# A change to a kernel

A Trainium2 kernel in Tile for eight cores. Each change is traced through the code before it is run; then its result is given, and at the end why.

## The inputs

From the reference program:

~~~python
D_MODEL = 1024
BATCH = 1
SEQ = 512
DEPTH = 1
HEAD_DIM = 64
SB_HEADS = 8
SW_HEADS = 8
SW_KV_HEADS = 2
SW_GROUP = SW_HEADS // SW_KV_HEADS
WINDOW = 128
BLOCK = 128
D_FF = 4 * D_MODEL
PLE_DIM = 256
N_BUCKETS = 32
MAX_DISTANCE = 128
EPS = 1e-6
SB_W = SB_HEADS * HEAD_DIM
SW_QW = SW_HEADS * HEAD_DIM
SW_KVW = SW_KV_HEADS * HEAD_DIM
IN_COLS = 3 * SB_W + SW_QW + 2 * SW_KVW + 2 * D_MODEL
kernel_name = "stick_breaking_swa_sink_hybrid_block"
_first_inputs = setup_float32
_narrow_inputs = setup_float32
_drawn_inputs = setup_float32
def setup_float32(seed: int = 0) -> dict:
    key = jax.random.key(0)
    ks = jax.random.split(key, 20)
    f32 = jnp.float32
    def nrm(k, shape, fan_in):
        return jax.random.normal(k, shape, f32) * (fan_in ** -0.5)
    return {
        "x": jax.random.normal(ks[0], (BATCH, SEQ, D_MODEL), f32),
        "p": jax.random.normal(ks[1], (DEPTH, BATCH, SEQ, PLE_DIM), f32),
        "w_in": nrm(ks[2], (DEPTH, D_MODEL, IN_COLS), D_MODEL),
        "w_up_a": nrm(ks[3], (DEPTH, SB_W, D_MODEL), SB_W),
        "w_up_b": nrm(ks[4], (DEPTH, SW_QW, D_MODEL), SW_QW),
        "w_o": nrm(ks[5], (DEPTH, D_MODEL, D_MODEL), D_MODEL),
        "w_ff1": nrm(ks[6], (DEPTH, D_MODEL, D_FF), D_MODEL),
        "w_ff2": nrm(ks[7], (DEPTH, D_FF, D_MODEL), D_FF),
        "w_pe": nrm(ks[8], (DEPTH, PLE_DIM, D_MODEL), PLE_DIM),
        "w_pg": nrm(ks[9], (DEPTH, D_MODEL, D_MODEL), D_MODEL),
        "g_mix": 1.0 + 0.01 * jax.random.normal(ks[10], (DEPTH, D_MODEL), f32),
        "g_mlp": 1.0 + 0.01 * jax.random.normal(ks[11], (DEPTH, D_MODEL), f32),
        "g_pe": 1.0 + 0.01 * jax.random.normal(ks[12], (DEPTH, D_MODEL), f32),
        "g_final": 1.0 + 0.01 * jax.random.normal(ks[13], (D_MODEL,), f32),
        "sinks": 0.5 * jax.random.normal(ks[14], (DEPTH, SW_HEADS), f32),
        "rel_bias": 0.5 * jax.random.normal(ks[15], (N_BUCKETS, SW_HEADS), f32),
    }
def setup_float32(seed=0):
    import zlib
    import numpy as np
    out = dict(_first_inputs(seed))
    spreads = {}
    factors = {}
    for name, (base, spread) in spreads.items():
        noise = np.random.default_rng([zlib.crc32(name.encode()), seed]).standard_normal(out[name].shape)
        drawn = base * np.exp(spread * noise) if base else spread * noise
        out[name] = __import__('jax').numpy.asarray(drawn.astype(out[name].dtype))
    for name, factor in factors.items():
        out[name] = (out[name] * factor).astype(out[name].dtype)
    return out
def setup_float32(seed=0):
    out = dict(_narrow_inputs(seed))
    wider = {'g_mix': 12.0, 'g_mlp': 7.61, 'g_pe': 12.0, 'g_final': 6.2, 'sinks': 12.0}
    for name, times in wider.items():
        mean = out[name].mean()
        out[name] = (mean + times * (out[name] - mean)).astype(out[name].dtype)
    return out
def setup_float32(seed=0):
    import zlib
    import numpy as np
    out = dict(_drawn_inputs(seed))
    spreads = {}
    factors = {'g_pe': 3.916}
    for name, (base, spread) in spreads.items():
        noise = np.random.default_rng([zlib.crc32(name.encode()), seed]).standard_normal(out[name].shape)
        drawn = base * np.exp(spread * noise) if base else spread * noise
        out[name] = __import__('jax').numpy.asarray(drawn.astype(out[name].dtype))
    for name, factor in factors.items():
        out[name] = (out[name] * factor).astype(out[name].dtype)
    return out
def setup_inputs():
    return {k: jnp.asarray(v).astype(jnp.bfloat16) for k, v in setup_float32(0).items()}
~~~

## The kernel

This version passes the check below.

~~~python
import math
import numpy as np
import ml_dtypes
from concourse import mybir
import concourse.bass as bass
from concourse.replica_groups import get_cc_xor_peer_info
BF = mybir.dt.bfloat16
F32 = mybir.dt.float32
ACT = mybir.ActivationFunctionType
ALU = mybir.AluOpType
ALLC = ("core_a", "core_b", "hbm")
NEG = -1e30
EPS = 1e-6
def input_shard_spec():
    return {
        "p": (None, None, ALLC, None),
        "w_ff1": (None, None, ALLC),
        "w_ff2": (None, ALLC, None),
        "sinks": (None, ALLC),
        "rel_bias": (None, ALLC),
    }
def _bucket_table():
    d = np.arange(128)
    df = np.maximum(d, 1).astype(np.float32)
    large = 16 + (np.log(df / np.float32(16)) / np.float32(math.log(8.0)) * np.float32(16)).astype(np.int32)
    large = np.minimum(large, 31)
    return np.where(d < 16, d, large)
def _consts():
    b = _bucket_table()
    c = np.zeros((33, 384), np.float32)
    for u in range(384):
        d = 255 - u
        if 0 <= d < 128:
            c[b[d], u] = 1.0
        else:
            c[32, u] = NEG
    return c
def kernel(tc, ins, outs):
    nc = tc.nc
    G = [list(range(8))]
    cst = _consts()
    cst_d = nc.inline_tensor(cst.astype(ml_dtypes.bfloat16))
    x_in = ins["x"][0]
    w_in = ins["w_in"][0].rearrange("(k p) n -> p k n", p=128)
    with (
        tc.sbuf_pool(name="sb", bufs=1) as sb,
        tc.tile_pool(name="dr", bufs=1, space=bass.MemoryType.DRAM) as dr,
        tc.psum_pool(name="psA", bufs=1) as psp,
    ):
        def ps(shape, bank, dt=F32, nm="ps"):
            return psp.tile(shape, dt, name=nm, tag=f"bank{bank}")
        g_send = [sb.tile([128, 8, 64], BF, name=f"g_send{m}") for m in range(2)]
        g_recv = [sb.tile([128, 8, 64], BF, name=f"g_recv{m}") for m in range(2)]
        o_send = sb.tile([128, 8, 64], BF, name="o_send")
        o_recv = sb.tile([128, 8, 64], BF, name="o_recv")
        NAG = 4
        h_send = [sb.tile([128, 2, 64], BF, name=f"h_send{j}") for j in range(NAG)]
        h_recv = [sb.tile([128, 8, 2, 64], BF, name=f"h_recv{j}") for j in range(NAG)]
        RSP = ((0, 0, 4), (0, 4, 4), (1, 0, 4), (1, 4, 2), (1, 6, 2))
        r_send = [sb.tile([128, 8, n, 32], BF, name=f"r_send{j}") for j, (_, _, n) in enumerate(RSP)]
        r_recv = [sb.tile([128, 8, n, 32], BF, name=f"r_recv{j}") for j, (_, _, n) in enumerate(RSP)]
        f_recv = [sb.tile([128, 8, 256], BF, name=f"f_recv{j}") for j in range(4)]
        shared = [*g_recv, o_recv, *h_recv, *r_recv, *f_recv]
        with tc.collective(replica_groups=G, shared_outs=[t[:] for t in shared], sems=16) as cc:
            sem_g0, sem_g1, sem_o, *rest = cc.sems
            sem_h, sem_r, sem_f = rest[0:4], rest[4:9], rest[9:13]
            ms = tc.manual_schedule(engines={mybir.EngineType.PE, mybir.EngineType.Activation, mybir.EngineType.DVE, mybir.EngineType.SP, mybir.EngineType.Pool})
            ms.__enter__()
            junk = sb.tile([128, 512], BF, name="junk")
            nc.vector.memset(junk[:], 0.0)
            dmy = sb.tile([128, 1], F32, name="dmy")
            nc.vector.memset(dmy[:], 0.0)
            wp = ps([128, 512], 0, nm="wp")
            def warm(n, c=512):
                for _ in range(n):
                    nc.tensor.matmul(wp[:, 0:c], junk[:, 0:128], junk[:, 0:c], start=True, stop=True)
            xt = [sb.tile([128, 1024], BF, name=f"x{t}") for t in range(4)]
            cb = sb.tile([33, 384], BF, name="cb")
            gm8 = sb.tile([8, 128], BF, name="gm8")
            g16 = sb.tile([24, 128], BF, name="g16")
            rel4 = sb.tile([33, 1], BF, name="rel4")
            snk1 = sb.tile([1, 1], BF, name="snk1")
            wqk = sb.tile([128, 8, 256], BF, name="wqk")
            wv = sb.tile([128, 8, 128], BF, name="wv")
            wg = sb.tile([128, 8, 256], BF, name="wg")
            rb_ = ins["rel_bias"][:]
            nc.scalar.dma_start(out=gm8[:], in_=ins["g_mix"][0].rearrange("(k p) -> k p", p=128))
            nc.scalar.dma_start(out=xt[2][:], in_=x_in[256:384, :])
            nc.scalar.activation(dmy[:], dmy[:], ACT.Softplus)
            def load_x(t):
                nc.sync.dma_start(out=xt[t][:], in_=x_in[t * 128:(t + 1) * 128, :])
            load_x(0)
            load_x(1)
            pid = nc.sync.partition_id()
            grp = pid // 4
            nc.sync.dma_start(out=wqk[:, :, 128:192], in_=w_in[:, :, bass.ds(pid * 64 + 512, 64)])
            nc.sync.dma_start(out=wqk[:, :, 192:256], in_=w_in[:, :, bass.ds(grp * 64 + 2048, 64)])
            load_x(3)
            nc.sync.dma_start(out=wqk[:, :, 0:64], in_=w_in[:, :, bass.ds(pid * 64, 64)])
            nc.sync.dma_start(out=wqk[:, :, 64:128], in_=w_in[:, :, bass.ds(pid * 64 + 1536, 64)])
            nc.sync.dma_start(out=wg[:], in_=w_in[:, :, bass.ds(pid * 256 + 2304, 256)])
            line = sb.tile([1, 384], BF, name="line")
            bias = sb.tile([128, 256], BF, name="bias")
            def affine(t, pat, cm, base, op, fill):
                nc.gpsimd.affine_select(out=t, in_=t, compare_op=op, fill=fill, base=base, pattern=pat, channel_multiplier=cm)
            identt = sb.tile([128, 128], BF, name="identt")
            nc.gpsimd.memset(identt[:], 0.0)
            affine(identt[:], [[-1, 128]], 1, 0, ALU.not_equal, 1.0)
            ident = identt[:]
            identf = sb.tile([128, 128], F32, name="identf")
            hm = sb.tile([128, 1], F32, name="hm")
            epsc = sb.tile([128, 1], F32, name="epsc")
            nc.gpsimd.memset(epsc[:], EPS)
            nc.gpsimd.memset(hm[:], -0.5)
            fold = sb.tile([128, 128], F32, name="fold")
            ones = sb.tile([128, 128], BF, name="ones")
            msk = sb.tile([128, 128], BF, name="msk")
            tri = sb.tile([128, 128], BF, name="tri")
            negs = sb.tile([128, 128], BF, name="negs")
            nc.gpsimd.dma_start(out=rel4[0:32], in_=rb_)
            nc.gpsimd.dma_start(out=cb[:], in_=cst_d[:])
            nc.gpsimd.memset(rel4[32:33], 1.0)
            nc.gpsimd.memset(ones[:], 1.0)
            flip = sb.tile([128, 128], BF, name="flip")
            def pool_consts():
                nc.gpsimd.memset(msk[:], 0.0)
                affine(msk[:], [[1, 128]], -1, 0, ALU.is_gt, NEG)
                nc.gpsimd.memset(tri[:], -1.0)
                affine(tri[:], [[-1, 128]], 1, 0, ALU.is_ge, 0.0)
                nc.gpsimd.memset(negs[:], -1.0)
                nc.gpsimd.memset(flip[:], 0.0)
                affine(flip[:], [[1, 128]], 1, -127, ALU.not_equal, 1.0)
            def pool_late():
                nc.gpsimd.tensor_copy(identf[:], ident)
                nc.gpsimd.memset(fold[:], 0.0)
                for b in (0, 32, -32, 64, -64, 96, -96):
                    affine(fold[:], [[-1, 128]], 1, b, ALU.not_equal, 1.0)
            def rsqrt_col(dst, ss, n, tagn):
                mean = sb.tile([n, 1], F32, name="mean" + tagn)
                nc.vector.tensor_scalar(mean[:], ss, 1.0 / 1024, EPS, ALU.mult, ALU.add)
                nc.gpsimd.tensor_tensor(dst, mean[:], hm[0:n], ALU.pow)
            gv4 = sb.tile([128, 32], F32, name="gv4")
            hT = sb.tile([128, 8, 512], BF, name="hT")
            ss0 = sb.tile([128, 4], F32, name="ss0")
            r0 = sb.tile([128, 4], F32, name="r0")
            mean0 = sb.tile([128, 4], F32, name="mean0")
            sq0 = sb.tile([128, 1024], BF, name="sq0")
            qT = sb.tile([128, 512], BF, name="qT")
            kT = sb.tile([128, 512], BF, name="kT")
            dg0 = [sb.tile([128, 128], BF, name=f"dg0{t}") for t in range(4)]
            gvp0 = ps([128, 8], 1, BF, nm="gvp0")
            kp = ps([128, 512], 7, nm="kp")
            qp = ps([128, 384], 6, nm="qp")
            tps = [[ps([128, 4, 128], 2 + 2 * (t % 2) + hf, nm=f"tp{t}") for hf in range(2)] for t in range(4)]
            def cs(t, n=1):
                return slice(t * 128, (t + n) * 128)
            def square(t):
                nc.scalar.activation(sq0[:], xt[t][:], ACT.Square, accum_out=ss0[:, t:t + 1])
                nc.gpsimd.tensor_scalar(mean0[:, t:t + 1], ss0[:, t:t + 1], 1.0 / 1024, EPS, ALU.mult, ALU.add)
                nc.gpsimd.tensor_tensor(r0[:, t:t + 1], mean0[:, t:t + 1], hm[:], ALU.pow)
            def diag(t):
                nc.vector.tensor_scalar(dg0[t][:], ident, r0[:, t:t + 1], None, ALU.mult)
            def transp(t):
                for k in range(8):
                    nc.tensor.matmul(tps[t][k // 4][:, k % 4, :], xt[t][:, cs(k)], ident, start=True, stop=True, skip_group_check=True)
            def evac(t, hf):
                h4 = slice(hf * 4, hf * 4 + 4)
                nc.vector.tensor_tensor(hT[:, h4, cs(t)], tps[t][hf][:], gv4[:, h4].unsqueeze(2).to_broadcast([128, 4, 128]), ALU.mult)
            def evac_act(t, hf):
                for k in range(4):
                    kk = hf * 4 + k
                    nc.scalar.mul(hT[:, kk, cs(t)], tps[t][hf][:, k, :], gv4[:, kk:kk + 1])
            def proj(dst, w, t, o=None, ks=range(8)):
                o = t if o is None else o
                for k in ks:
                    nc.tensor.matmul(dst[:, cs(o)], w[:, k], hT[:, k, cs(t)], start=(k == 0), stop=(k == 7), skip_group_check=True)
            for t in range(3):
                square(t)
            wq_, wk_ = wqk[:, :, 0:128], wqk[:, :, 128:256]
            rb = sb.tile([128, 512], BF, name="rb")
            hTs = sb.tile([128, 8, 512], BF, name="hTs")
            def scale_h(eng, k):
                eng.tensor_tensor(hTs[:, k], hT[:, k], rb[:], ALU.mult)
            warm(6)
            nc.tensor.transpose(gvp0[:, 0:8], gm8[:], ident[0:8, 0:8])
            nc.vector.tensor_copy(gv4[:, 0:8], gvp0[:, 0:8])
            transp(0)
            evac(0, 0)
            evac(0, 1)
            transp(1)
            lp = ps([1, 384], 1, nm="lp")
            nc.tensor.matmul(lp[:], rel4[:], cb[:], start=True, stop=True)
            evac(1, 0)
            evac(1, 1)
            transp(2)
            evac(2, 0)
            evac_act(2, 1)
            square(3)
            nc.scalar.copy(line[:], lp[:])
            pool_consts()
            for t in range(3):
                diag(t)
            nc.sync.dma_start(out=wv[:, :, 0:64], in_=w_in[:, :, bass.ds(pid * 64 + 1024, 64)])
            nc.sync.dma_start(out=wv[:, :, 64:128], in_=w_in[:, :, bass.ds(grp * 64 + 2176, 64)])
            nc.sync.dma_start(out=snk1[:], in_=ins["sinks"][:])
            l_ = line[:]
            nc.sync.dma_start(out=bias[:], in_=bass.AP(tensor=l_.tensor, offset=l_.offset, ap=[list(l_.ap[0]), [1, 128], [1, 256]]))
            wab = sb.tile([128, 8, 1024], BF, name="wab")
            for ab, nm_ in enumerate(("w_up_a", "w_up_b")):
                wu = ins[nm_][0]
                if ab == 1:
                    nc.sync.dma_start(out=g16[0:8], in_=ins["g_mlp"][0].rearrange("(k p) -> k p", p=128))
                    nc.sync.dma_start(out=g16[8:16], in_=ins["g_pe"][0].rearrange("(k p) -> k p", p=128))
                    nc.sync.dma_start(out=g16[16:24], in_=ins["g_final"][:].rearrange("(k p) -> k p", p=128))
                for i in range(4):
                    nc.sync.dma_start(out=wab[:, 4 * ab + i, :], in_=bass.AP(tensor=wu.tensor, offset=wu.offset + i * 16 * 1024, ap=[[64 * 1024, 8], [1024, 16], [1, 1024]]))
            xo = sb.tile([64, 1024], BF, name="xo")
            wo = sb.tile([128, 8, 1024], BF, name="wo")
            wo_d = ins["w_o"][0].rearrange("(k p) n -> p k n", p=128)
            nc.sync.dma_start(out=wo[:, 0:4:2], in_=wo_d[:, 0:4:2])
            nc.sync.dma_start(out=wo[:, 4:8:2], in_=wo_d[:, 4:8:2])
            nc.sync.dma_start(out=wo[:, 1], in_=wo_d[:, 1])
            nc.sync.dma_start(out=wo[:, 3], in_=wo_d[:, 3])
            pt = sb.tile([64, 256], BF, name="pt")
            wpe = sb.tile([128, 2, 1024], BF, name="wpe")
            proj(kp, wk_, 0)
            proj(kp, wk_, 1, ks=range(4))
            transp(3)
            evac(3, 0)
            evac(3, 1)
            diag(3)
            proj(kp, wk_, 1, ks=range(4, 8))
            proj(kp, wk_, 2)
            rbp = ps([128, 384], 2, nm="rbp")
            rbp3 = ps([128, 128], 1, nm="rbp3")
            for t in range(3):
                nc.tensor.matmul(rbp[:, cs(t)], ones[:], dg0[t][:], start=True, stop=True, skip_group_check=True)
            nc.scalar.copy(rb[:, 0:384], rbp[:])
            proj(qp, wq_, 0)
            proj(kp, wk_, 3)
            nc.tensor.matmul(rbp3[:], ones[:], dg0[3][:], start=True, stop=True, skip_group_check=True)
            nc.scalar.copy(rb[:, 384:512], rbp3[:])
            proj(qp, wq_, 1)
            proj(qp, wq_, 2)
            q3p = ps([128, 128], 0, nm="q3p")
            proj(q3p, wq_, 3, 0)
            nc.vector.tensor_tensor(kT[:], kp[:], rb[:], ALU.mult)
            for k in range(6, 8):
                scale_h(nc.gpsimd, k)
            pool_late()
            scale_h(nc.vector, 0)
            nc.vector.scalar_tensor_tensor(qT[:, 0:384], qp[:], 0.125, rb[:, 0:384], ALU.mult, ALU.mult)
            nc.vector.scalar_tensor_tensor(qT[:, 384:512], q3p[:], 0.125, rb[:, 384:512], ALU.mult, ALU.mult)
            for k in range(1, 6):
                scale_h(nc.vector, k)
            vt = sb.tile([128, 4, 128], BF, name="vt")
            vp = ps([128, 4, 128], 0, nm="vp")
            def value(t):
                for k in range(8):
                    nc.tensor.matmul(vp[:, t, :], hTs[:, k, cs(t)], wv[:, k, :], start=(k == 0), stop=(k == 7), skip_group_check=True)
            z = [ps([128, 512 - 128 * s], 2 + s, nm=f"z{s}") for s in range(4)]
            sc = [ps([128, 2, 256], 6 + j, nm=f"sc{j}") for j in range(2)]
            def sc_v(n):
                return sc[n // 2][:, n % 2, 128 if n == 0 else 0:256]
            for s in range(4):
                nc.tensor.matmul(z[s][:], kT[0:64, cs(s)], qT[0:64, s * 128:512], start=True, stop=False, skip_group_check=True)
                lo = 128 if s == 0 else 0
                nc.tensor.matmul(sc_v(s), qT[64:128, cs(s)], kT[64:128, (s - 1) * 128 + lo:(s + 1) * 128], start=(s % 2 == 0), stop=False, skip_group_check=True)
            skp = ps([128, 1], 1, nm="skp")
            snk = sb.tile([128, 1], F32, name="snk")
            for s in range(4):
                nc.tensor.matmul(z[s][:, 0:128], ident, msk[:], start=False, stop=True, skip_group_check=True)
            for n in range(4):
                lo = 128 if n == 0 else 0
                nc.tensor.matmul(sc_v(n), flip[:], bias[:, lo:256], start=False, stop=True, skip_group_check=True)
            nc.tensor.matmul(skp[:], ones[0:1, :], snk1[:], start=True, stop=True)
            for t in range(2):
                value(t)
            spt = [sb.tile([128, 512 - 128 * s], BF, name=f"sp{s}") for s in range(4)]
            for s in range(4):
                nc.scalar.activation(spt[s][:], z[s][:], ACT.Softplus)
            mx = sb.tile([128, 4], F32, name="mx")
            nc.vector.reduce_max(mx[:, 0:1], sc[0][:, 0, 128:256], axis=mybir.AxisListType.X)
            nc.vector.reduce_max(mx[:, 1:2], sc[0][:, 1, :], axis=mybir.AxisListType.X)
            nc.vector.reduce_max(mx[:, 2:4], sc[1][:], axis=mybir.AxisListType.X)
            nc.vector.tensor_copy(snk[:], skp[:])
            nm = sb.tile([128, 4], F32, name="nm")
            nc.vector.tensor_scalar(nm[:], mx[:], snk[:, 0:1], -1.0, ALU.max, ALU.mult)
            gps = [ps([128, 512], 1 - m, nm=f"gp{m}") for m in range(2)]
            def gate(m, ks):
                for k in ks:
                    nc.tensor.matmul(gps[m][:], wg[:, k, cs(m)], hTs[:, k, :], start=(k == 0), stop=(k == 7))
            for s in range(3, -1, -1):
                for jb in range(3, s - 1, -1):
                    nc.tensor.matmul(z[s][:, (jb - s) * 128:], tri[:] if jb == s else negs[:], spt[jb][:], start=False, stop=True, skip_group_check=True)
            nc.vector.tensor_copy(vt[:, 0:2], vp[:, 0:2])
            for t in range(2, 4):
                value(t)
            gate(0, range(2))
            e = sb.tile([128, 4, 256], BF, name="e")
            den = sb.tile([128, 4], F32, name="den")
            es = sb.tile([128, 4], F32, name="es")
            rd = sb.tile([128, 4], F32, name="rd")
            pr = sb.tile([128, 4, 256], BF, name="pr")
            prT = sb.tile([128, 8, 128], BF, name="prT")
            at = [sb.tile([128, 512 - 128 * s], BF, name=f"at{s}") for s in range(4)]
            nc.scalar.activation(es[:], nm[:], ACT.Exp, bias=snk[:, 0:1])
            for n in range(4):
                lo = 128 if n == 0 else 0
                nc.scalar.activation(e[:, n, lo:256], sc_v(n), ACT.Exp, bias=nm[:, n:n + 1], accum_out=den[:, n:n + 1])
            for s in range(4):
                nc.scalar.activation(at[s][:], z[s][:], ACT.Exp)
            ptp = ps([128, 8, 128], 6, BF, nm="ptp")
            def sw_add(n):
                nc.vector.tensor_tensor(den[:, n:n + 1], den[:, n:n + 1], es[:, n:n + 1], ALU.add)
            def sw_rec(n):
                nc.vector.reciprocal(rd[:, n:n + 1], den[:, n:n + 1])
            def sw_mul(n):
                lo = 128 if n == 0 else 0
                nc.vector.tensor_scalar(pr[:, n, lo:256], e[:, n, lo:256], rd[:, n:n + 1], None, ALU.mult)
                for b in range(lo // 128, 2):
                    nc.tensor.transpose(ptp[:, 2 * n + b, :], pr[:, n, b * 128:(b + 1) * 128], ident)
            sw_add(0)
            sw_rec(0)
            sw_add(1)
            sw_mul(0)
            sw_rec(1)
            sw_add(2)
            sw_mul(1)
            sw_rec(2)
            sw_add(3)
            sw_mul(2)
            sw_rec(3)
            gate(0, range(2, 3))
            sw_mul(3)
            nc.vector.tensor_copy(vt[:, 2:4], vp[:, 2:4])
            g16p = ps([128, 24], 3, BF, nm="g16p")
            nc.tensor.transpose(g16p[:], g16[:], ident[0:24, 0:24])
            gate(0, range(3, 5))
            nc.vector.tensor_copy(prT[:, 1:8], ptp[:, 1:8])
            ob = ps([128, 512], 7, nm="ob")
            for n in range(4):
                if n > 0:
                    nc.tensor.matmul(ob[64:128, cs(n)], vt[:, n - 1, 64:128], prT[:, 2 * n, :], start=True, stop=False, skip_group_check=True)
                nc.tensor.matmul(ob[64:128, cs(n)], vt[:, n, 64:128], prT[:, 2 * n + 1, :], start=(n == 0), stop=True, skip_group_check=True)
            oa = ps([128, 512], 2, nm="oa")
            for s in range(4):
                nc.tensor.matmul(oa[0:64, s * 128:], vt[:, s, 0:64], at[s][:], start=(s == 0), stop=(s == 3), skip_group_check=True)
            nc.vector.tensor_copy(o_send[64:128].rearrange("p a b -> p (a b)"), ob[64:128, :])
            o_trig = nc.scalar.copy(o_send[0:64].rearrange("p a b -> p (a b)"), oa[0:64, :])
            nc.vector.tensor_copy(gv4[:, 8:32], g16p[:])
            gate(0, range(5, 8))
            g_trig0 = nc.scalar.activation(g_send[0][:].rearrange("p a b -> p (a b)"), gps[0][:], ACT.Tanh, scale=0.5)
            gate(1, range(8))
            def after(dma, trig):
                tc.add_manual_dep(dma.ins, trig.ins.name, mybir.DependencyInfo(mybir.DependencyClass.Sync, mybir.DependencyReason.DATA), reason="after the exchange")
            inc = cc.remote_dma_broadcast_einops(o_recv[:], o_send[:], remote_sem=sem_o, rearrange="R (j d) S f -> S (R d) j f", sizes={"d": 16})
            cc.wait_inc(sem_o, inc, acquire=[o_recv[:]])
            wf1 = sb.tile([128, 8, 512], BF, name="wf1")
            wf1_d = ins["w_ff1"][0].rearrange("(k p) n -> p k n", p=128)
            after(nc.sync.dma_start(out=xo[:], in_=x_in[bass.ds(pid * 64, 64), :]), o_trig)
            after(nc.sync.dma_start(out=pt[:], in_=ins["p"][0, 0]), o_trig)
            for m in range(2):
                if m == 1:
                    after(nc.sync.dma_start(out=wo[:, 5], in_=wo_d[:, 5]), g_trig0)
                    g_trig = nc.scalar.activation(g_send[m][:].rearrange("p a b -> p (a b)"), gps[m][:], ACT.Tanh, scale=0.5)
                inc = cc.remote_dma_broadcast_einops(g_recv[m][:], g_send[m][:], remote_sem=(sem_g0, sem_g1)[m], rearrange="R p S f -> S p R f")
                cc.wait_inc((sem_g0, sem_g1)[m], inc, acquire=[g_recv[m][:]])
            yab = [[ps([128, 4, 64], (3, 4, 0, 2)[2 * par + ab], nm="yab") for ab in range(2)] for par in range(2)]
            xp = [ps([128, 128], b_, nm=f"xp{b_}") for b_ in (6, 1, 7, 5)]
            mg = sb.tile([128, 8, 64], BF, name="mg")
            t1 = sb.tile([128, 8, 64], BF, name="t1")
            t2 = sb.tile([128, 8, 64], BF, name="t2")
            u_mm = {}
            def up(par):
                c = slice(par, 8, 2)
                for ab, t_ in enumerate((t1, t2)):
                    y = yab[par][ab]
                    for m in range(par, 8, 2):
                        for j in range(4):
                            u_mm[(par, ab, m)] = nc.tensor.matmul(y[:, m // 2, :], wab[:, 4 * ab + j, cs(m)], o_recv[:, 4 * ab + j, :], start=(j == 0), stop=(j == 3), skip_group_check=True)
                    nc.vector.scalar_tensor_tensor(t_[:, c], g_recv[par][:, 4 * ab:4 * ab + 4], 1.0, y[:], ALU.add, ALU.mult)
                nc.vector.tensor_tensor(mg[:, c], t1[:, c], t2[:, c], ALU.add)
            def wo_mm(mm, ks):
                for k in ks:
                    last = nc.tensor.matmul(xp[mm // 2][:, (mm % 2) * 64:(mm % 2 + 1) * 64], wo[:, k, cs(mm)], mg[:, k, :], start=(k == 0 and mm % 2 == 0), stop=(k == 7), skip_group_check=True)
                return last
            up(0)
            u_ = u_mm[(0, 0, 4)]
            after(nc.sync.dma_start(out=wo[:, 7], in_=wo_d[:, 7]), u_)
            wpe_d = ins["w_pe"][0].rearrange("(k p) n -> p k n", p=128)
            after(nc.sync.dma_start(out=wpe[:, 0], in_=wpe_d[:, 0]), u_)
            after(nc.sync.dma_start(out=wf1[:, 0], in_=wf1_d[:, 0]), u_)
            after(nc.sync.dma_start(out=wpe[:, 1], in_=wpe_d[:, 1]), u_)
            up(1)
            xop = ps([128, 10, 64], 3, BF, nm="xop")
            for k in range(8):
                nc.tensor.transpose(xop[:, k, :], xo[:, cs(k)], ident[0:64, 0:64])
            for k in range(2):
                nc.tensor.transpose(xop[:, 8 + k, :], pt[:, cs(k)], ident[0:64, 0:64])
            def wf1_scale(k):
                nc.vector.tensor_scalar(wf1[:, k], wf1[:, k], gv4[:, 8 + k:9 + k], None, ALU.mult)
            xoT = sb.tile([128, 512], BF, name="xoT")
            pT = sb.tile([128, 2, 64], BF, name="pT")
            nc.scalar.copy(xoT[:], xop[:, 0:8].rearrange("p a b -> p (a b)"))
            nc.scalar.copy(pT[:], xop[:, 8:10])
            x1 = sb.tile([128, 8, 64], F32, name="x1")
            x1f = x1[:].rearrange("p a b -> p (a b)")
            def x1_piece(hf):
                c = slice(hf * 128, hf * 128 + 128)
                nc.vector.scalar_tensor_tensor(x1f[:, c], xp[hf][:], 0.5, xoT[:, c], ALU.mult, ALU.add)
            def wo_even(hf):
                for k in (0, 2, 4, 6):
                    for mm in (2 * hf, 2 * hf + 1):
                        last = wo_mm(mm, (k,))
                return last
            for hf in range(2):
                e_mm = wo_even(hf)
            for hf in range(NAG):
                if hf == 2:
                    b_mm = wo_even(2)
                    after(nc.sync.dma_start(out=wf1[:, 4:6], in_=wf1_d[:, 4:6]), b_mm)
                    wo_even(3)
                for mm in range(hf * 2, hf * 2 + 2):
                    wo_mm(mm, (1, 3, 5))
                for mm in range(hf * 2, hf * 2 + 2):
                    b_mm = wo_mm(mm, (7,))
                if hf == 0:
                    after(nc.scalar.dma_start(out=wf1[:, 1], in_=wf1_d[:, 1]), e_mm)
                    after(nc.sync.dma_start(out=wf1[:, 2:4], in_=wf1_d[:, 2:4]), b_mm)
                c = slice(hf * 128, hf * 128 + 128)
                h_trig = nc.vector.scalar_tensor_tensor(h_send[hf][:].rearrange("p a b -> p (a b)"), xp[hf][:], 0.5, xoT[:, c], ALU.mult, ALU.add)
                inc = cc.remote_dma_broadcast_einops(h_recv[hf][:], h_send[hf][:], remote_sem=sem_h[hf], repeat="R p m f -> S p R m f")
                cc.wait_inc(sem_h[hf], inc, acquire=[h_recv[hf][:]])
                if hf == 0:
                    x1_piece(0)
            after(nc.sync.dma_start(out=wf1[:, 6:8], in_=wf1_d[:, 6:8]), h_trig)
            wf1_scale(0)
            x1_piece(3)
            x1_piece(2)
            for c in (slice(0, 128), slice(128, 512)):
                nc.vector.tensor_scalar(wf1[:, 1, c], wf1[:, 1, c], gv4[:, 9:10], None, ALU.mult)
            x1_piece(1)
            wf1_scale(2)
            wf1_scale(3)
            wf2 = sb.tile([128, 4, 1024], BF, name="wf2")
            after(nc.sync.dma_start(out=wf2[:], in_=ins["w_ff2"][0].rearrange("(k p) n -> p k n", p=128)), h_trig)
            wpg = sb.tile([128, 8, 1024], BF, name="wpg")
            wpg_d = ins["w_pg"][0].rearrange("(k p) n -> p k n", p=128)
            after(nc.sync.dma_start(out=wpg[:, 0:2], in_=wpg_d[:, 0:2]), h_trig)
            for k in (2, 4):
                after(nc.sync.dma_start(out=wpg[:, k:k + 2], in_=wpg_d[:, k:k + 2]), h_trig)
            gfb = sb.tile([128, 256], BF, name="gfb")
            gf_ = ins["g_final"][:]
            def qp_(q):
                return slice(32 * q, 32 * q + 32), slice(256 * q, 256 * q + 256)
            def ta(a):
                return slice(32 * a, 32 * a + 32)
            peh = sb.tile([128, 2, 256], BF, name="peh")
            pep = ps([128, 2, 256], 4, nm="pep")
            xq = [ps([128, 256], b_, nm=f"xq{b_}") for b_ in (3, 6)]
            def pe_mm(k):
                for a in range(2):
                    for q in range(4):
                        p_, c_ = qp_(q)
                        nc.tensor.matmul(pep[p_, a, :], pT[:, k, ta(a)], wpe[:, k, c_], start=(k == 0 and a == 0), stop=(k == 1), skip_group_check=True)
            pe_mm(0)
            pe_mm(1)
            sq1 = sb.tile([128, 512], BF, name="sq1")
            nc.scalar.activation(sq1[:], x1f, ACT.Square)
            nc.scalar.copy(peh[:], pep[:])
            pid_act = nc.scalar.partition_id()
            for k in range(4, 6):
                nc.vector.tensor_scalar(wf1[:, k], wf1[:, k], gv4[:, 8 + k:9 + k], None, ALU.mult)
            hp = [ps([128, 512], b_, nm=f"hp{m}") for m, b_ in enumerate((2, 5, 0, 7))]
            hid = [sb.tile([128, 512], BF, name=f"hid{m}") for m in range(4)]
            rl = [sb.tile([128, 512], BF, name=f"rl{m}") for m in range(4)]
            for k in range(6):
                for m in range(4):
                    nc.tensor.matmul(hp[m][:], wf1[:, k, cs(m)], h_recv[k // 2][:, :, k % 2, :], start=(k == 0), stop=False, skip_group_check=True)
            wf1_scale(6)
            wf1_scale(7)
            ssb = ps([128, 64], 1, nm="ssb")
            for k in range(8):
                nc.tensor.matmul(ssb[:], ones[:], sq1[:, k * 64:(k + 1) * 64], start=(k == 0), stop=(k == 7))
            x1m = sb.tile([128, 4, 32], F32, name="x1m")
            x1h, x1l = [sb.tile([128, 4, 32], BF, name=nm_) for nm_ in ("x1h", "x1l")]
            rr = sb.tile([128, 64], F32, name="rr")
            nc.vector.tensor_scalar(rr[:], ssb[:], 1.0 / 1024, EPS, ALU.mult, ALU.add)
            nc.vector.tensor_tensor(x1m[:], x1[:, 4:8, 32:64], rr[:, 32:64].unsqueeze(1).to_broadcast([128, 4, 32]), ALU.mult)
            nc.vector.tensor_copy(x1h[:], x1m[:])
            nc.vector.tensor_tensor(x1l[:], x1m[:], x1h[:], ALU.subtract)
            for m in range(4):
                for k in range(6, 8):
                    nc.tensor.matmul(hp[m][:], wf1[:, k, cs(m)], h_recv[k // 2][:, :, k % 2, :], start=False, stop=(k == 7), skip_group_check=True)
                nc.scalar.activation(rl[m][:], hp[m][:], ACT.Relu)
                nc.vector.tensor_tensor(hid[m][:], rl[m][:], rl[m][:], ALU.mult)
            nc.scalar.activation(dmy[:], hid[3][:, 0:1], ACT.Sigmoid, scale=0.0)
            nc.vector.reciprocal(rr[:], rr[:])
            fbk = ((4, 1), (2, 5), (0, 7), (4,), (1, 2))
            def ff2(j):
                a, m0, n = RSP[j]
                if j < 4:
                    fp = [ps([128, 2, 256], b_, nm="fp") for b_ in fbk[j]]
                    dst = [fp[i // 2][:, i % 2, :] for i in range(n)]
                    first = [i % 2 == 0 for i in range(n)]
                else:
                    fp = [ps([128, 256], b_, nm="fp") for b_ in fbk[j]]
                    dst = [f[:] for f in fp]
                    first = [True] * n
                if j == 0:
                    order = [(i, k) for i in range(n) for k in range(2)] + [(i, k) for k in (2, 3) for i in range(n)]
                else:
                    order = [(i, k) for i in range(n) for k in range(4)]
                for i, k in order:
                    h_ = hid[k][:].rearrange("p (s t) -> p s t", t=64)[:, :, ta(a)]
                    nc.tensor.matmul(dst[i], wf2[:, k, cs(m0 + i)], h_, start=(k == 0 and first[i]), stop=(k == 3), skip_group_check=True)
                def view(i0, n_):
                    return r_send[j][:, :, i0:i0 + n_, :].rearrange("p s m f -> p m s f")
                def src(f):
                    return f[:].rearrange("p m (s f) -> p m s f", f=32)
                cp = None
                if j < 3:
                    nc.scalar.copy(view(0, 2), src(fp[0]))
                    if j < 1:
                        cp = nc.vector.tensor_copy(view(2, 2), src(fp[1]))
                    else:
                        cp = nc.scalar.copy(view(2, 2), src(fp[1]))
                elif j == 3:
                    nc.scalar.copy(view(0, 2), src(fp[0]))
                else:
                    nc.scalar.copy(r_send[j][:, :, 0, :], fp[0][:].rearrange("p (s f) -> p s f", f=32))
                    nc.scalar.copy(r_send[j][:, :, 1, :], fp[1][:].rearrange("p (s f) -> p s f", f=32))
                inc = cc.remote_dma_broadcast_einops(r_recv[j][:], r_send[j][:], remote_sem=sem_r[j], rearrange="R p S m f -> S p R m f")
                cc.wait_inc(sem_r[j], inc, acquire=[r_recv[j][:]])
                return cp
            x2b = [sb.tile([128, 8, 32], BF, name=f"x2b{a}") for a in range(2)]
            sq2 = [sb.tile([128, 8, 32], BF, name=f"sq2{a}") for a in range(2)]
            tmp = [sb.tile([128, 8, 32], F32, name=f"tmp{a}") for a in range(2)]
            x2g = [sb.tile([128, 8, 32], BF, name=f"x2g{a}") for a in range(2)]
            rsum = [sb.tile([128, 4, 32], F32, name=f"rsum{j}") for j in range(3)]
            def rrb(j):
                a, _, n = RSP[j]
                return rr[:, ta(a)].unsqueeze(1).to_broadcast([128, n, 32])
            def msl(j):
                return slice(RSP[j][1], RSP[j][1] + RSP[j][2])
            def red_sum(j):
                nc.vector.tensor_reduce(rsum[j][:], r_recv[j][:].rearrange("p r m f -> p m f r"), axis=mybir.AxisListType.X, op=ALU.add)
            def red_mm(j, xr, first=True):
                for r in range(8):
                    nc.tensor.matmul(xr[:], ident, r_recv[j][:, r], start=(r == 0 and first), stop=(r == 7))
            def red_tmp(j, xr):
                a = RSP[j][0]
                nc.vector.tensor_tensor(tmp[a][:, msl(j)], xr, rrb(j), ALU.mult)
            def red_x2(j):
                a = RSP[j][0]
                nc.vector.tensor_tensor(x2b[a][:, msl(j)], tmp[a][:, msl(j)], x1[:, msl(j), ta(a)], ALU.add)
            def red_sq(a, m0, m1):
                nc.scalar.activation(sq2[a][:, m0:m1], x2b[a][:, m0:m1], ACT.Square)
            def red_g(a, m0, m1):
                nc.gpsimd.tensor_tensor(x2g[a][:, m0:m1], x2b[a][:, m0:m1], gv4[:, 16 + m0:16 + m1].unsqueeze(2).to_broadcast([128, m1 - m0, 32]), ALU.mult)
            lg = [ps([128, 256], b_, nm=f"lg{b_}") for b_ in (0, 7)]
            def lg_mm(a, k):
                for q in range(4):
                    p_, c_ = qp_(q)
                    nc.tensor.matmul(lg[a][p_, :], x2g[a][:, k, :], wpg[:, k, c_], start=(k == 0), stop=(k == 7), skip_group_check=True)
            def xt_mm(a):
                for k in range(8):
                    nc.tensor.matmul(xq[a][qp_(k // 2)[0], cs(k % 2)], x2b[a][:, k, :], ident, start=(k % 2 == 0), stop=True, skip_group_check=True)
            def ss_mm(a):
                for k in range(8):
                    for q in range(4):
                        nc.tensor.matmul(ss2[a][qp_(q)[0], :], sq2[a][:, k, :], ones[:, 0:1], start=(k == 0), stop=(k == 7), skip_group_check=True)
            cp0 = ff2(0)
            after(nc.sync.dma_start(out=wpg[:, 6], in_=wpg_d[:, 6]), cp0)
            gcp = ff2(1)
            after(nc.sync.dma_start(out=wpg[:, 7], in_=wpg_d[:, 7]), gcp)
            after(nc.sync.dma_start(out=gfb[:], in_=bass.AP(tensor=gf_.tensor, offset=gf_.offset, ap=[[256, 4], [0, 32], [1, 256]])), gcp)
            ff2(2)
            red_sum(0)
            red_tmp(0, rsum[0][:])
            red_x2(0)
            red_g(0, 0, 4)
            red_sq(0, 0, 4)
            ff2(3)
            red_sum(1)
            red_tmp(1, rsum[1][:])
            red_x2(1)
            red_g(0, 4, 8)
            ff2(4)
            red_sq(0, 4, 8)
            red_sum(2)
            xr4 = ps([128, 4, 32], 5, nm="xr4")
            for i in range(2):
                c = slice(2 * i, 2 * i + 2)
                nc.tensor.matmul(xr4[:, c], ident, x1h[:, c], start=(i == 0), stop=False, skip_group_check=True)
                nc.tensor.matmul(xr4[:, c], ident, x1l[:, c], start=False, stop=False, skip_group_check=True)
            for k in range(5):
                lg_mm(0, k)
            r3 = [sb.tile([128, 1], F32, name=f"r3{a}") for a in range(2)]
            mean2 = [sb.tile([128, 1], F32, name=f"mean2{a}") for a in range(2)]
            def rms2(a):
                if a == 0:
                    nc.scalar.activation(mean2[a][:], ss2[a][:], ACT.Identity, scale=1.0 / 1024, bias=epsc[:, 0:1])
                else:
                    nc.vector.tensor_scalar(mean2[a][:], ss2[a][:], 1.0 / 1024, EPS, ALU.mult, ALU.add)
                nc.gpsimd.tensor_tensor(r3[a][:], mean2[a][:], hm[:], ALU.pow)
            ss2 = [ps([128, 1], 2, nm="ss2a"), None]
            ss_mm(0)
            rms2(0)
            for k in range(5, 8):
                lg_mm(0, k)
            red_tmp(2, rsum[2][:])
            red_x2(2)
            nc.vector.tensor_tensor(sq2[1][:, 0:4], x2b[1][:, 0:4], x2b[1][:, 0:4], ALU.mult)
            red_g(1, 0, 4)
            for j in (3, 4):
                for r in range(8):
                    nc.tensor.matmul(xr4[:, 2 * j - 6:2 * j - 4], ident, r_recv[j][:, r], start=False, stop=(r == 7), skip_group_check=True)
            nc.vector.tensor_tensor(x2b[1][:, 4:8], xr4[:], rr[:, 32:64].unsqueeze(1).to_broadcast([128, 4, 32]), ALU.mult)
            red_g(1, 4, 8)
            xt_mm(0)
            th, tp_, yb, yg, sq3 = [[sb.tile([128, 256], BF, name=f"{nm_}{a}") for a in range(2)] for nm_ in ("th", "tp_", "yb", "yg", "sq3")]
            ss3, rt4, r4 = [[sb.tile([128, 1], F32, name=f"{nm_}{a}") for a in range(2)] for nm_ in ("ss3", "rt4", "r4")]
            ss3p = [ps([128, 1], b_, nm="ss3p") for b_ in (5, 1)]
            def tanh(a):
                nc.scalar.activation(th[a][:], lg[a][:], ACT.Sigmoid, scale=r3[a][:, 0:1])
            def y_out(a):
                nc.vector.tensor_tensor(yb[a][:], tp_[a][:], xq[a][:], ALU.add)
            def y_gate(a):
                nc.vector.tensor_tensor(tp_[a][:], th[a][:], peh[:, a], ALU.mult)
            def y_sq(a):
                nc.vector.scalar_tensor_tensor(sq3[a][:], yb[a][:], 1.0, yb[a][:], ALU.mult, ALU.mult, accum_out=ss3[a][:])
                nc.tensor.matmul(ss3p[a][:], fold[:], ss3[a][:], start=True, stop=True)
            def y_gf(a):
                nc.vector.tensor_tensor(yg[a][:], yb[a][:], gfb[:], ALU.mult)
            def y_rms(a):
                nc.scalar.activation(rt4[a][:], ss3p[a][:], ACT.Sqrt, scale=1.0 / 1024, bias=epsc[:, 0:1])
                nc.vector.reciprocal(r4[a][:], rt4[a][:])
                for h in range(2):
                    p_ = slice(64 * h, 64 * h + 64)
                    if h == 0:
                        nc.vector.tensor_scalar(f_recv[2 * a + h][p_, 0], yg[a][p_], r4[a][p_, 0:1], None, ALU.mult)
                    else:
                        nc.scalar.mul(f_recv[2 * a + h][p_, 0], yg[a][p_], r4[a][p_, 0:1])
            tanh(0)
            red_sq(1, 4, 8)
            y_gate(0)
            y_out(0)
            for k in range(4):
                lg_mm(1, k)
            ss2[1] = ps([128, 1], 4, nm="ss2b")
            ss_mm(1)
            rms2(1)
            for k in range(4, 8):
                lg_mm(1, k)
            xt_mm(1)
            y_sq(0)
            y_gf(0)
            tanh(1)
            nc.scalar.activation(dmy[:], th[1][:, 0:1], ACT.Sqrt, scale=0.0)
            rsqrt_col(r4[0][:], ss3p[0][:], 128, "d")
            y_gate(1)
            y_out(1)
            def f_half(h):
                p_ = slice(64 * h, 64 * h + 64)
                nc.vector.tensor_scalar(f_recv[h][p_, 0], yg[0][p_], r4[0][p_, 0:1], None, ALU.mult)
            f_half(0)
            y_sq(1)
            f_half(1)
            y_gf(1)
            y_rms(1)
            ms.__exit__(None, None, None)
            for arm in tc.SwitchCoreId([mybir.EngineType.Pool], n=128):
                r = arm.logical % 8
                if r != 0:
                    info = get_cc_xor_peer_info(arm.logical, r)
                    for j in range(4):
                        p_ = slice(64 * (j % 2), 64 * (j % 2) + 64)
                        cc.remote_dma(f_recv[j][p_, r], f_recv[j][p_, 0], remote_sem=sem_f[j], pid=info.peer_pid, routing_id=info.peer_routing_id, dma_engine_mask=info.peer_dma_mask)
                else:
                    tot = 0
                    for q in range(1, 8):
                        tot += bin(get_cc_xor_peer_info(arm.logical + q, q).peer_dma_mask).count("1")
                    for j in range(4):
                        p_ = slice(64 * (j % 2), 64 * (j % 2) + 64)
                        cc.wait_inc(sem_f[j], tot, acquire=[f_recv[j][p_]])
            o_ = outs[0][0]
            for j in range(4):
                a, h = j // 2, j % 2
                for q in range(2):
                    eng, who = (nc.sync, pid) if q == 0 else (nc.scalar, pid_act)
                    od = bass.AP(tensor=o_.tensor, offset=o_.offset + a * 32 * 1024 + h * 512 + q * 256, ap=[[1024, 32], [64 * 1024, 8], [1, 256]])
                    p0 = 64 * h + 32 * q
                    eng.dma_start(out=od, in_=f_recv[j][p0:p0 + 32], cond=(who == 0))
~~~

## The check

Each version is built for the chip and then run in the instruction-level simulator with its race detector on. The run must end, and the outputs must be finite and agree with the reference within bounds. A version can fail by a data race, a semaphore race, a deadlock, NaN or inf, wrong values, a read of memory that it has not written, or a refusal by the build. The simulator fills memory that was never written with NaN and refuses most reads of bytes that still belong to an earlier tile. Tile gives a tile its slot at its first write; tiles of one tag take their slots in the order in which the code first writes them, while other ready work may be reordered; a deadlock over slots is found when the kernel is built.

## Change 1, to the kernel above

~~~diff
--- before.py
+++ after.py
@@ -149,7 +149,7 @@
             kT = sb.tile([128, 512], BF, name="kT")
             dg0 = [sb.tile([128, 128], BF, name=f"dg0{t}") for t in range(4)]
             gvp0 = ps([128, 8], 1, BF, nm="gvp0")
-            kp = ps([128, 512], 7, nm="kp")
+            kp = ps([128, 384], 7, nm="kp")
             qp = ps([128, 384], 6, nm="qp")
             tps = [[ps([128, 4, 128], 2 + 2 * (t % 2) + hf, nm=f"tp{t}") for hf in range(2)] for t in range(4)]
             def cs(t, n=1):
@@ -196,7 +196,6 @@
             evac(2, 0)
             evac_act(2, 1)
             square(3)
-            nc.scalar.copy(line[:], lp[:])
             pool_consts()
             for t in range(3):
                 diag(t)
@@ -236,22 +235,24 @@
             for t in range(3):
                 nc.tensor.matmul(rbp[:, cs(t)], ones[:], dg0[t][:], start=True, stop=True, skip_group_check=True)
             nc.scalar.copy(rb[:, 0:384], rbp[:])
+            nc.scalar.copy(line[:], lp[:])
+            nc.vector.tensor_tensor(kT[:, 0:384], kp[:], rb[:, 0:384], ALU.mult)
             proj(qp, wq_, 0)
-            proj(kp, wk_, 3)
+            k3p = ps([128, 128], 3, nm="k3p")
+            proj(k3p, wk_, 3, 0)
+            proj(qp, wq_, 1)
             nc.tensor.matmul(rbp3[:], ones[:], dg0[3][:], start=True, stop=True, skip_group_check=True)
             nc.scalar.copy(rb[:, 384:512], rbp3[:])
-            proj(qp, wq_, 1)
             proj(qp, wq_, 2)
             q3p = ps([128, 128], 0, nm="q3p")
             proj(q3p, wq_, 3, 0)
-            nc.vector.tensor_tensor(kT[:], kp[:], rb[:], ALU.mult)
+            nc.vector.tensor_tensor(kT[:, 384:512], k3p[:], rb[:, 384:512], ALU.mult)
             for k in range(6, 8):
                 scale_h(nc.gpsimd, k)
             pool_late()
-            scale_h(nc.vector, 0)
             nc.vector.scalar_tensor_tensor(qT[:, 0:384], qp[:], 0.125, rb[:, 0:384], ALU.mult, ALU.mult)
             nc.vector.scalar_tensor_tensor(qT[:, 384:512], q3p[:], 0.125, rb[:, 384:512], ALU.mult, ALU.mult)
-            for k in range(1, 6):
+            for k in range(6):
                 scale_h(nc.vector, k)
             vt = sb.tile([128, 4, 128], BF, name="vt")
             vp = ps([128, 4, 128], 0, nm="vp")
~~~

### Trace

1. Hunks in order.
 - `kp` shrinks from `[128, 512]` to `[128, 384]` in tag `bank7`.
 - `nc.scalar.copy(line[:], lp[:])` leaves its place after `square(3)`. It involves `lp` (`bank1`) and the SBUF tile `line`.
 - That copy reappears after `nc.scalar.copy(rb[:, 0:384], rbp[:])`.
 - `kT` is written in two parts: 0:384 from `kp`, 384:512 from a new `k3p` `[128, 128]` in `bank3`.
 - `proj(qp, wq_, 1)` moves ahead of the `rbp3` matmul.
 - `scale_h(nc.vector, 0)` moves below the two `qT` writes, into `range(6)`.

2. Does any use of `kp` pass column 384? The remaining writers are `proj(kp, wk_, 0)`, `1` (k 0..3, then 4..7) and `2`. With `o = t`, `cs(2)` is 256:384, the last column. The reader `kT[:, 0:384] = kp[:] * rb[:, 0:384]` has 384 on every side. The old `proj(kp, wk_, 3)` is gone. Closed by `cs(t)`.

3. Is `bank3` free for `k3p`? With `2 + 2 * (t % 2) + hf`, bank 3 holds `tps[0][1]`, then `tps[2][1]`, then `k3p`, then `z[1]`. The last reader of `tps[2][1]` is `evac_act(2, 1)` on ScalarE, ahead of `square(3)` and needing nothing from `k3p`. `z[1]`'s first matmul follows `kT[:, 384:512]`, which reads `k3p`; that DVE instruction needs `rb[:, 384:512]`, made from `rbp3`, issued by PE before `z`. No circle. `proj(k3p, wk_, 3, 0)` gives `o = 0`, so `cs(0)` is 0:128, inside the tile, with start at k = 0 and stop at k = 7. The other groups open near it sit in banks 6, 7 and 2, so its `first_mm` clears none of their bits.

4. Does the late `lp` read block `bank1`? Order there: `gvp0`, `lp`, `rbp3`, `skp`. `rbp3`'s first write waits for the `line` copy. ScalarE reaches that copy after the `rb[:, 0:384]` copy, which waits on the three `rbp` matmuls, issued by PE before `rbp3`. These need `diag(0..2)`, already queued on DVE. No circle among PE, ACT and DVE.

5. Vector order: `diag(3)`, `kT[:, 0:384]`, `kT[:, 384:512]`, two `qT`, `scale_h` 0..5. `kT[:, 0:384]` needs `rb[:, 0:384]` (ScalarE, from `rbp`) and `kp` through `proj(kp, wk_, 2)`; both are written above it and need only earlier DVE work. Each instruction has one PSUM input, `kp` or `k3p`, with `rb` in SBUF, so the one-PSUM-input rule in the Trainium skill's PSUM page holds. `scale_h(nc.vector, 0)` still precedes `value(t)`, the first reader of `hTs`. Closed.

6. Who writes `line` before its first read? Its only reader is
`nc.sync.dma_start(out=bias[:], in_=bass.AP(tensor=l_.tensor, offset=l_.offset, ...))`,
on the SP queue, in the section after `for t in range(3): diag(t)` and the `snk1` load. Its only writer is the `line` copy. Before the change the copy stood above `pool_consts()`, ahead of that DMA. Now it stands after the `rbp` loop, behind `proj(kp, wk_, 0)`, `transp(3)` and `proj(kp, wk_, 2)`, all of which come below the DMA in the code. `line = sb.tile([1, 384], ...)` is only a declaration; no memset or other write exists.

7. Could dependency tracking still put the copy first? The order of dependencies follows the order in which instructions are traced. The DMA is traced first and sees no earlier write of `line`, so it has no read-after-write edge. The later copy gains a write-after-read edge on the DMA, which enforces the wrong direction: the copy waits until the DMA has read. No `add_manual_dep` joins them, and the SP queue and ScalarE have no other ordering. So on every schedule the DMA reads 128 overlapping windows of 256 elements from `line` bytes that nothing has written, or from a tile that has no slot yet, since the slot is given at the first write.

8. What follows: the bytes are NaN fill, and `nc.tensor.matmul(sc_v(n), flip[:], bias[:, lo:256], ...)`, which reads `bias`, feeds `sc`, `mx` and `e`. That is later than the read itself. The remaining moves add nothing: `wp` in `bank0` and `q3p` keep their order, and `proj(qp, wq_, 1)` still follows `proj(qp, wq_, 0)` in the same bank.

9. Weighing: banks, shapes and engine order close. The `bias` DMA's read of `line` is certain to come before the only write, and it is met before any NaN reaches an output. The forecast is a failure on a read of never-written memory; a build refusal over a tile read before it has a slot is the lesser possibility.

Verdict before the run: it reads memory that it has not written, or goes out of bounds (chance of passing: 3 in 100).

### Result

The version read memory that it had not written, or went out of bounds.

~~~text
concourse.bass_interp.WorkerFailure: Worker process crashed during simulation: 1 (exit code 1), 2 (exit code 1), 3 (exit code 1), 4 (exit code 1), 5 (exit code 1), 6 (exit code 1), 7 (exit code 1), 8 (exit code 1)
Worker 1 raised RuntimeError: Attempt to read data for sbuf tensor line_166 (id: 48) accessed memory that's uninitialized
(The other workers' errors are in this exception's `raised`, and on stderr.)
~~~

## Trying a fix

Step 6 found this fault: `line_166` in the message is the tile `line`, and the refused read is the `bias` DMA, traced above `nc.scalar.copy(line[:], lp[:])`. The repair must trace the copy first. Moving the DMA below it keeps the change's ScalarE order.

~~~diff
--- before.py
+++ after.py
@@ -203,6 +203,4 @@
             nc.sync.dma_start(out=wv[:, :, 64:128], in_=w_in[:, :, bass.ds(grp * 64 + 2176, 64)])
             nc.sync.dma_start(out=snk1[:], in_=ins["sinks"][:])
-            l_ = line[:]
-            nc.sync.dma_start(out=bias[:], in_=bass.AP(tensor=l_.tensor, offset=l_.offset, ap=[list(l_.ap[0]), [1, 128], [1, 256]]))
             wab = sb.tile([128, 8, 1024], BF, name="wab")
             for ab, nm_ in enumerate(("w_up_a", "w_up_b")):
@@ -237,4 +235,6 @@
             nc.scalar.copy(rb[:, 0:384], rbp[:])
             nc.scalar.copy(line[:], lp[:])
+            l_ = line[:]
+            nc.sync.dma_start(out=bias[:], in_=bass.AP(tensor=l_.tensor, offset=l_.offset, ap=[list(l_.ap[0]), [1, 128], [1, 256]]))
             nc.vector.tensor_tensor(kT[:, 0:384], kp[:], rb[:, 0:384], ALU.mult)
             proj(qp, wq_, 0)
~~~

The DMA now follows the only write of `line` and waits for it, and `bias` is still written before the `flip` matmuls read it. On SP it stands behind the `wo` loads, none of which needs `bias`. The copy needs `lp` and earlier ScalarE work, which no later SP transfer feeds, so no circle forms. Steps 2 to 5 clear `kp`, `k3p` and the banks. The remaining risk is a second fault in the new `k3p` slot order, which looks small. Chance of passing: 93 in 100.

The patched version passed the check.

The run confirms that the patched version builds and passes in the simulator; it was not run on a chip. The patch cures the fault: the `bias` load now waits for the copy that fills `line`. It keeps every line of the change and gives up the load's early place on SP, now behind the `w_up_a`, `w_up_b`, gain and `wo` loads. Putting the copy back after `square(3)` would also set the order, at the cost of its late place.

## Why change 1 failed

The deciding rule is that Tile takes dependencies in the order in which instructions are traced, so a read traced before its only write gets no wait for it. Before the change, the copy stood above the SP load, and that order gave the load its wait.

The fault would be met on a chip too: the DMA would fetch whatever SBUF held, and `bias` enters the scores through the `flip` matmuls. What values a chip would give: not run.

The trace in hindsight. The forecast was right, and steps 6 and 7 decided it; both hold on recount. Step 7 left open whether the read would meet unwritten bytes or a tile without a slot, and step 9 a refusal by the build; the message settles it as an uninitialized read in simulation. The patched version keeps the new `kp`, `k3p` and `kT` pieces and the late read of `lp`, so its pass agrees with steps 2 to 5 for the simulator, though no run tested any of these hunks alone.

To carry over. When a change moves a write of a tile down in a Tile kernel, or a read of it up, find every read that needs that write, DMAs through a hand-built `bass.AP` included, and check that the write still comes before it in the order in which the code is traced.
